# A change to a kernel

A Trainium2 kernel in raw Bass. Each change is traced through the code before it is run; then its result is given, and at the end why.

## The inputs

From the reference program:

~~~python
D_MODEL = 1024
BATCH = 1
SEQ = 512
DEPTH = 2
DEC_BATCH = 8
DEC_SEQ = 8
PAST_LEN = 2048
PAGE_SIZE = 128
HEAD_DIM = 64
A_HEADS = 8
A_KV_HEADS = 2
IDX_HEADS = 8
IDX_DIM = 64
TOPK_MAX = 256
B_HEADS = 8
C_HEADS = 8
C_KV_HEADS = 4
D_FF = 4 * D_MODEL
ROPE_THETA = 10000.0
NORM_EPS = 1e-6
SUBLN_EPS = 1e-5
Q_BLOCK = 128
A_Q_W = A_HEADS * HEAD_DIM
A_KV_W = A_KV_HEADS * HEAD_DIM
IDX_Q_W = IDX_HEADS * IDX_DIM
B_W = B_HEADS * HEAD_DIM
AB_SECTIONS = (A_Q_W, A_KV_W, A_KV_W, IDX_Q_W, IDX_DIM, IDX_HEADS, B_W, B_W, B_W)
AB_IN_W = A_Q_W + 2 * A_KV_W + IDX_Q_W + IDX_DIM + IDX_HEADS + 3 * B_W
AB_OUT_W = A_Q_W + B_W
C_Q_W = C_HEADS * 2 * HEAD_DIM
C_KV_W = C_KV_HEADS * 2 * HEAD_DIM
C_IN_W = C_Q_W + 2 * C_KV_W
kernel_name = 'hybrid_dsa_stickbreak_diffattn_step'
~~~

The reference program's inputs, by name, type and shape:

~~~text
x_prompt: float32 [1, 512, 1024]
x_sample: float32 [8, 8, 1024]
cache_a_k: float32 [1, 160, 128, 2, 64]
cache_a_v: float32 [1, 160, 128, 2, 64]
cache_a_kidx: float32 [1, 160, 128, 64]
cache_b_k: float32 [1, 160, 128, 8, 64]
cache_b_v: float32 [1, 160, 128, 8, 64]
cache_c_k: float32 [1, 160, 128, 4, 128]
cache_c_v: float32 [1, 160, 128, 4, 128]
page_table: int32 [8, 16]
norm_mix_pre: float32 [2, 1024]
norm_mix_post: float32 [2, 1024]
norm_ffn_pre: float32 [2, 1024]
norm_ffn_post: float32 [2, 1024]
w_in_ab: float32 [1, 1024, 2888]
w_out_ab: float32 [1, 1024, 1024]
w_in_c: float32 [1, 1024, 2048]
w_out_c: float32 [1, 1024, 1024]
c_lambda_q1: float32 [1, 64]
c_lambda_k1: float32 [1, 64]
c_lambda_q2: float32 [1, 64]
c_lambda_k2: float32 [1, 64]
c_subln: float32 [1, 128]
w_up: float32 [2, 1024, 4096]
w_down: float32 [2, 4096, 1024]
~~~

## The kernel

This version passes the check below. Parts that the changes do not touch are left out, as marked.

~~~python
import math
from contextlib import ExitStack
import concourse.bass as bass
import numpy as np
from concourse import mybir
F32 = mybir.dt.float32
I32 = mybir.dt.int32
ALU = mybir.AluOpType
ACT = mybir.ActivationFunctionType
AX = mybir.AxisListType
ds = bass.ds
P = 128
D = 1024
KD = D // P
SEQ = 512
NB, NQ = 8, 8
NS = NB * NQ
T = SEQ + NS
TH = T // 2
PAGES = 16
GP = 4
HD = 64
# ... lines 23 to 63 left out
def constants():
# ... lines 65 to 83 left out
    put("strict", np.where(k < q, 0.0, -BIG))
# ... lines 85 to 104 left out
def trunk(nc, x_t, weights, w_v_ab, w_v_c, gains, subln, lambdas, const, pages, kidx, kv_ab, kv_c,
          y_t, ak_t, ik_t, bk_t, v_ab, ck_t, v_c):
    with ExitStack() as ctx:
        def sb(name, width, dt=F32):
            return ctx.enter_context(nc.sbuf_tensor(name, [P, width], dt))
        def sem(name):
            return ctx.enter_context(nc.semaphore(name))
        n_phys = kidx.shape[0]
        cst = sb("cst", CW)
        C = {n: cst[:, COFF[n]:COFF[n] + w] for n, w in CONST}
# ... lines 115 to 121 left out
        arena = sb("arena", 33768)
# ... lines 123 to 135 left out
        sqs0 = sb("sqs", 2 * T)
        sqs = sqs0[:].rearrange("p (s t) -> p s t", s=2)
        rstd = sb("rstd", T)
        rope_t = sqs[:, 0]
        IQ, IK, AQ, AK, BQ, BK = 0, 4, 5, 9, 10, 14
        N_I = IK + 1
        VW = 648
        qk = area(0, 18 * T).rearrange("p (c t) -> p c t", c=18)
        vt0 = 18 * T
        vt = area(vt0, 5 * VW).rearrange("p (t w) -> p t w", t=5)
# ... lines 146 to 150 left out
        qc = area(0, 12 * T).rearrange("p (c t) -> p c t", c=12)
        vc0 = 12 * T
        vtc = area(vc0, 5 * 512).rearrange("p (t w) -> p t w", t=5)
        trc = vc0 + 5 * 512
        wvc = area(RNG0, KD * 512).rearrange("p (k w) -> p k w", k=KD)
        ps = [ctx.enter_context(nc.psum_tensor(f"ps{i}", [P, 1024], F32)) for i in range(4)]
        loads = sem("loads")
        wv_landed = sem("wv_landed")
        w_landed = [sem(f"w_landed{i}") for i in range(RING)]
        w_used = sem("w_used")
        dense_out = sem("dense_out")
        rot_done, rope_done = sem("rot_done"), sem("rope_done")
        rope_read = sem("rope_read")
        sq_ready, sq_used = sem("sq_ready"), sem("sq_used")
        rstd_ready = sem("rstd_ready")
        relu_sq = sem("relu_sq")
        vtok_ready, vtok_out = sem("vtok_ready"), sem("vtok_out")
        ready0 = sem("ready0")
        kidx_landed = sem("kidx_landed")
        kidx_landed_pool = sem("kidx_landed_pool")
        kv_landed = [sem(f"kv_landed{i}") for i in range(KVR)]
        kv_free = sem("kv_free")
        stored = sem("stored")
        h_ready, x_ready = sem("h_ready"), sem("x_ready")
# ... lines 175 to 182 stand in the diff
        for kind in "ABC":
            PH[kind] = {n: sem(f"p{kind}_{n}") for n in
                        ("staged", "q_staged", "qk", "read", "max", "exp", "expo", "soft", "turned", "turn_out", "pv", "out")}
        SM = {}
        for kind in ("ab", "c"):
            SM[kind] = {n: sem(f"s{kind}_{n}") for n in
                        ("staged", "qk", "out_a", "out_b", "max", "prob", "sp1", "sp2", "sp3", "prob_b", "turned",
                         "turn_a", "turn_b", "pv", "weighed", "picked", "done")}
# ... lines 191 to 201 stand in the diff
        PB0 = prompt_buffers(tr0, 0)
        PB1 = prompt_buffers(trc, trc + 7168)
        UNITS_OF = {kind: [(r, i) for r in range(2) for i in range(1 if kind == "I" else 0, 4)] for kind in "IABC"}
        BODIES = {"I": 2, "A": 2, "B": 2, "C": 4}
        LAST_READ = {"A": "read", "B": "expo", "C": "exp"}
        EARLY = "A"
        def pipeline(eng, kind, lag, emit):
            bodies, n = BODIES[kind], 8
            for t in range(n):
                emit(0, t, lambda back, t=t: t >= back)
            with eng.Fori(1, bodies) as it:
                for t in range(n):
                    emit(it, t, lambda back: True)
            for t in range(lag):
                emit(bodies, t, lambda back, t=t: t < back)
        def unit_of(kind, it, t, back):
            u = t - back
            n = 8
            body = it if u >= 0 else it - 1
            r, i = UNITS_OF[kind][u % n]
            return body, r, i, u % n, it * n + (u + 1)
# ... lines 223 to 225 left out
        pt_a = [qk[:, AQ + m, 0:512 if m < 4 else P] for m in range(5)]
# ... lines 227 to 252 left out
        flip, junk, cum = ([area(at + SEL_AT[j], SEL_W[j]) for j in range(4)] for at in (0, tr0, tr0 + SEL_AT[4]))
# ... lines 254 to 260 left out
        def load_index_keys(eng, p, s, h, landed_sem):
            for g in range(PAGES // 2):
                page = eng.value_load(ptab[0:1, ds(p * 2 * PAGES + (s * PAGES + h * 8 + g), 1)] if not isinstance(p, int)
                                      else ptab[0:1, p * 2 * PAGES + s * PAGES + h * 8 + g:p * 2 * PAGES + s * PAGES + h * 8 + g + 1],
                                      min_val=0, max_val=n_phys - 1)
                to = kx[s][64 * h:64 * h + 64, ds(p * 1024 + g * P, P)] if not isinstance(p, int) else \
                    kx[s][64 * h:64 * h + 64, p * 1024 + g * P:p * 1024 + (g + 1) * P]
                eng.dma_start(to, kidx[ds(page, 1)].rearrange("o d t -> (o d) t")).then_inc(landed_sem, 16)
        def load_part(eng, slots, source, width, v, p, freed):
            for e in range(2):
                for g in slots:
                    at = p * 2 * PAGES + (e * PAGES + g * GP)
                    pages_of = [eng.value_load(ptab[0:1, at + pp:at + pp + 1] if isinstance(p, int) else ptab[0:1, ds(at + pp, 1)],
                                               min_val=0, max_val=n_phys - 1) for pp in range(GP)]
                    eng.wait_ge(kv_free, freed + (e * 4 + g))
                    eng.sem_inc(slot_free, 1)
                    for pp, page in enumerate(pages_of):
                        eng.dma_start(kv_ring[:, g, pp * width:(pp + 1) * width],
                                      source[v, ds(page, 1)].rearrange("o p x -> (o p) x")).then_inc(kv_landed[g], 16)
        def load_layer0(eng, slots):
            load_part(eng, slots, kv_ab, 640, 0, 0, 1)
            with eng.Fori(1, NB // 2) as p:
                load_part(eng, slots, kv_ab, 640, 0, p, p * 16 + (1 - 8))
                load_part(eng, slots, kv_ab, 640, 1, p - 1, p * 16 + 1)
            load_part(eng, slots, kv_ab, 640, 1, NB // 2 - 1, 8 * (NB - 1) + 1)
        def load_layer1(eng, slots):
            with eng.Fori(0, NB // 2) as p:
                for v in range(2):
                    load_part(eng, slots, kv_c, 512, v, p, p * 16 + (64 + KVR + v * 8 + 1))
        @block.sync
        def _(sp):
# ... lines 292 to 299 left out
            with sp.Fori(0, NB // 2) as p:
# ... lines 301 to 311 left out
        def _(pool):
            def stream(g0, g1):
                def block(g, slot):
                    pool.wait_ge(w_used, g - (RING - 1))
                    src = weights[g] if isinstance(g, int) else weights[ds(g, 1)].rearrange("o p x -> (o p) x")
                    pool.dma_start(wring[:, slot], src.rearrange("p (k m) -> p k m", k=KD)).then_inc(w_landed[slot], 16)
                rounds = (g1 - g0) // RING
                with pool.Fori(0, rounds) as n:
                    for r in range(RING):
# ... lines 321 to 354 stand in the diff
            for p, h in ((0, 0), (0, 1), (1, 0), (1, 1)):
                load_index_keys(pool, p, 1, h, kidx_landed_pool)
            stream(RING, G_OUT0 + RING)
            for j in range(AK + 1 - AQ):
                pool.wait_ge(rope_read, j + 1)
                x = qk[:, AQ + j]
                pool.tensor_tensor(x, x, C["cos"], ALU.mult)
                pool.tensor_tensor(sqs[:, j % 2], sqs[:, j % 2], C["sin"], ALU.mult)
# ... lines 363 to 378 stand in the diff
            return t[:].rearrange("p (h x) -> p h x", h=2)[:, :, 0:TH]
        def two(ap):
            return ap.rearrange("p (h x) -> p h x", h=2)
        @block.tensor
        def _(pe):
# ... lines 384 to 390 left out
            def output(g, o, gstat, ostat, inp, sub, static, h0=None):
# ... lines 392 to 394 left out
                for b in range(sub):
                    slot = (gstat + b) % RING
                    pe.wait_ge(w_landed[slot], landed(g, gstat, b))
                    for k in range(KD):
                        if h0 is not None:
# ... lines 400 to 404 left out
            def landed(g, gstat, b):
                if isinstance(g, int):
                    return 16 * ((g + b) // RING + 1)
                return g[0] * (g[1] // RING * 16) + 16 * ((gstat + b) // RING + 1)
            def dense(g0, o0, n_out, inp, sub=1, peel=0, after=None, h0=None):
# ... lines 410 to 421 left out
                with pe.Fori(0, rounds) as i:
# ... lines 423 to 427 left out
            def rotate(o0, r0, src):
                def rot(j, jstat, static):
# ... lines 430 to 434 left out
                    for h in range(2):
                        mm = pe.matmul(ps[2][:, h * 512:h * 512 + TH], C["rot"],
                                       src[:, jstat - 1, h * TH:(h + 1) * TH] if static
                                       else src[:, ds(j - 1, 1), h * TH:(h + 1) * TH].rearrange("p o t -> p (o t)"),
# ... lines 439 to 441 left out
            def token_major(v0, w, width, landed_n, after=None):
                pe.wait_ge(wv_landed, landed_n)
                for t in range(5):
                    m = P if t < 4 else NS
                    if t >= 2:
                        pe.wait_ge(vtok_out, v0 + t - 1)
# ... lines 448 to 453 left out
                            mm = pe.matmul(out[0:m, 512:width], hs[:, k, t * P:t * P + m], w[:, k, 512:width],
                                           start=(k == 0), stop=(k == KD - 1))
# ... lines 456 to 499 stand in the diff
                    _, r, i, u, count = unit_of(kind, it, t, 2)
                    pe.wait_ge(ph["soft"], count)
                    if exists(3):
                        pe.wait_ge(ph["turn_out"], count - 1)
                    for s in range(streams):
                        for j in range(i + 1):
                            to = ps[2][:, s * 512 + j * P:s * 512 + (j + 1) * P]
                            p_tile = bufs["s"][:, u % 2, s * 512 + j * P:s * 512 + (j + 1) * P]
                            if kind == "B":
                                mm = pe.transpose(to, p_tile, C["ident"])
                            else:
                                mm = pe.matmul(to, p_tile, bufs["e"][:, u % 2, s * P:(s + 1) * P], start=True, stop=True)
                    mm.then_inc(ph["turned"], 1)
# ... lines 513 to 531 stand in the diff
                        scores(it, t, exists)
                        sums(it, t, exists, 2)
                    else:
# ... lines 535 to 541 stand in the diff
            rotate(O_AB, 0, qk)(N_I, N_I, True)
            pe.wait_ge(wv_landed, 16)
            for k in range(KD):
# ... lines 545 to 550 left out
            for t in range(4):
                pe.transpose(ps[0][:, t * 8:(t + 1) * 8], iw_t[:, t * P:(t + 1) * P], C["ident"][0:8, 0:8])
            pe.matmul(ps[0][:, 512:512 + NS], C["expand"][0:8, :], iw_t[:, SEQ:T], start=True, stop=True).then_inc(iw_a, 1)
            pe.wait_ge(iw_b, 2)
            pe.wait_ge(rope_done, N_I)
            pe.sem_inc(i_add, 2)
            parts = [(ps[0], 0, 512), (ps[0], 512, 512), (ps[1], 0, NS)]
            def clear(first):
                for t, lo, w in parts:
                    mm = pe.matmul(t[:, lo:lo + w], C["zeros"], cst[:, 0:w], start=first, stop=not first)
# ... lines 561 to 564 left out
            with pe.Fori(0, NB // 2) as p:
                for s in range(2):
# ... lines 567 to 569 left out
                    for h in range(2):
                        pe.matmul(ps[2][:, h * 512:(h + 1) * 512], qz_i[:, s], kx[s][:, ds(p * 1024 + h * 512, 512)], start=True, stop=True)
                    pe.matmul(ps[3][:, 0:NS], qz_i[:, s], qk[:, IK, SEQ:T], start=True, stop=True).then_inc(i_qk, 1)
                for s in range(2):
                    pe.wait_ge(i_relu, p * 2 + (s + 1))
                    for (t, lo, w), at in zip(parts, (0, 512, HALF)):
# ... lines 576 to 582 stand in the diff
                if j == 0:
                    pe.wait_ge(dense_out, N_AB)
                if j >= 2:
                    pe.wait_ge(rope_read, j - 1)
                for h in range(2):
                    mm = pe.matmul(ps[j % 2][:, h * 512:h * 512 + TH], C["rot"], qk[:, AQ + j, h * TH:(h + 1) * TH],
                                   start=True, stop=True)
                mm.then_inc(rot_done, 1)
            token_major(0, wv, 640, 16, after=rotate_a)
# ... lines 592 to 598 stand in the diff
                pe.wait_ge(sm["staged"], p + 1)
                for e in range(2):
                    for g in range(5):
                        m = e * 5 + g
                        w = 512 if g < 4 else NS
                        lo = (m % 2) * 512
# ... lines 605 to 607 left out
                        if g < 4:
                            pe.wait_ge(kv_landed[g], before + 64 * (e + 1))
# ... lines 610 to 612 left out
                        else:
                            ka, kb = qk[:, AK, SEQ:T], [qk[:, BK + c, SEQ:T] for c in range(4)]
                            pen = pen_s[:, HALF:IW]
                        for c in range(4):
                            pe.matmul(ps[1][64 * e:64 * e + 64, lo:lo + w], qz_b[:, e, c * 64:(c + 1) * 64], kb[c],
                                      start=(c == 0), stop=(c == 3))
                        mm = pe.matmul(ps[0][64 * e:64 * e + 64, lo:lo + w], qz_a[:, e], ka, start=True, stop=False)
                        if g < 4:
                            mm.then_inc(kv_free, 1)
                        pe.matmul(ps[0][64 * e:64 * e + 64, lo:lo + w], sel_e[:, e, min(g // 2, 1)], pen, start=False,
                                  stop=True).then_inc(sm["qk"], 1)
            def ab_transposes(p):
                sm = SM["ab"]
                for m in range(10):
# ... lines 627 to 636 left out
                    src = s_a if m < 5 else z_b
                    for j in range(4 * n, min(4 * n + 4, 17)):
                        mm = pe.transpose(ps[2][:, (m % 2) * 512 + (j % 4) * P:(m % 2) * 512 + (j % 4 + 1) * P],
                                          src[:, j * P:(j + 1) * P], C["ident"])
# ... lines 641 to 643 left out
            def ab_values(p, before):
                sm = SM["ab"]
                for e in range(2):
                    for t in range(17):
                        if t < 16:
                            g, pp = t // 4, t % 4
                            if pp == 0:
                                pe.wait_ge(kv_landed[g], before + 64 * (e + 1))
                            row = kv_ring[:, g, pp * 640:(pp + 1) * 640]
                        else:
                            row = vt[:, 4, 0:640]
# ... lines 655 to 660 left out
                mm.then_inc(sm["pv"], 1)
# ... lines 662 to 670 left out
            with pe.Fori(1, NB // 2) as p:
# ... lines 672 to 689 left out
            dense(G_C, O_C, N_C, hs, peel=4, after=rotate(O_C, 10, qc), h0=KD * 2)
# ... lines 691 to 693 left out
            pe.wait_ge(vtok_out, 10)
            pe.sem_inc(kv_free, KVR)
            pe.wait_ge(dense_out, O_C + N_C)
            prompt("C", PB1)
            def sample_c(p):
                sm = SM["c"]
                pe.wait_ge(sm["staged"], p + 1)
                for e in range(2):
                    for g in range(5):
                        m = e * 5 + g
                        w = 512 if g < 4 else NS
                        lo = (m % 2) * 512
                        if m >= 2:
                            pe.wait_ge(sm["out_a"], p * 10 + (m - 1))
                        if g < 4:
                            pe.wait_ge(kv_landed[g], p * 256 + (1024 + 64 * (e + 1)))
                            slot = kv_ring[:, g, 0:GP * 512].rearrange("p (n x) -> p n x", n=GP)
                            kc = [slot[:, :, P * c:P * (c + 1)] for c in range(4)]
                        else:
                            kc = [qc[:, 8 + c, SEQ:T] for c in range(4)]
                        for c in range(4):
                            mm = pe.matmul(ps[0][:, lo:lo + w], qz_c[:, e, c * P:(c + 1) * P], kc[c],
# ... lines 716 to 718 left out
                        mm.then_inc(sm["qk"], 1)
                for m in range(10):
# ... lines 721 to 725 left out
                    for j in range(4 * n, min(4 * n + 4, 17)):
                        mm = pe.transpose(ps[2][:, (m % 2) * 512 + (j % 4) * P:(m % 2) * 512 + (j % 4 + 1) * P],
                                          s_c[:, e, j * P:(j + 1) * P], C["ident"])
                    mm.then_inc(sm["turned"], 1)
                for e in range(2):
                    pe.wait_ge(sm["turn_a"], p * 10 + 5 * (e + 1))
                    for t in range(17):
# ... lines 733 to 737 left out
                        else:
                            row = vtc[:, 4, :]
# ... lines 740 to 743 left out
                    mm.then_inc(sm["pv"], 1)
# ... lines 745 to 750 left out
            with pe.Fori(0, NB // 2) as p:
# ... lines 752 to 763 left out
        def _(act):
            def norm(ni, src):
# ... lines 766 to 768 left out
                for k in range(KD):
# ... lines 770 to 773 left out
                    act.activation(sqs[:, k % 2], src[:, k], ACT.Square).then_inc(sq_ready, 1)
# ... lines 775 to 778 left out
            def outputs(g0, o0, n_out, dst, func, sub=1, d0=0):
                per = 4 if sub == 1 else 2
                rounds = n_out // per
                def one(g, o, j, static_j, jreg):
                    act.wait_ge(w_used, g)
                    to = dst[:, d0 + static_j] if jreg is None else dst[:, ds(jreg, 1)].rearrange("p o t -> p (o t)")
                    act.activation(two(to), halves(ps[j % 2]), func).then_inc(dense_out, 1)
                with act.Fori(0, rounds) as i:
                    for j in range(per):
                        one(i * (per * sub) + (g0 + (j + 1) * sub), None, o0 + j, j, i * per + (j + d0))
                for j in range(rounds * per, n_out):
                    one(g0 + (j + 1) * sub, None, o0 + j, j, None)
            def prompt_indexer(bufs):
                ph, units, n = PH["I"], UNITS_OF["I"], len(UNITS_OF["I"])
# ... lines 793 to 799 stand in the diff
                        psv = ps[t % 2][:].rearrange("p (s x) -> p s x", s=2)[:, :, 0:w]
                        act.activation(z, psv, ACT.Relu, scale=SCALE).then_inc(ph["read"], 1)
            def prompt(kind, bufs):
                ph = PH[kind]
                streams = 1 if kind == "C" else 2
                def both(t, w):
                    return t.rearrange("p (s x) -> p s x", s=2)[:, :, 0:w]
                def stage_q(it, r):
                    c = it * 2 + ({"A": AQ, "B": BQ, "C": 0}[kind] + r)
                    src = qc if kind == "C" else qk
                    q = src[:, c, 0:SEQ] if isinstance(c, int) else src[:, ds(c, 1), 0:SEQ].rearrange("p o t -> p (o t)")
                    act.activation(bufs["q"][:, r, 0:512], q, ACT.Copy, scale=SCALE).then_inc(ph["q_staged"], 1)
                def turned_out(it, t, exists):
                    if not exists(2):
                        return
                    _, r, i, u, count = unit_of(kind, it, t, 2)
# ... lines 816 to 822 stand in the diff
                        act.activation(bufs["pt"][:, u % 2, 0:w], ps[2][:, 0:w], ACT.Copy).then_inc(ph["turn_out"], 1)
                if kind == "A":
                    act.wait_ge(sel_done, 1)
                stage_q(0, 0)
                def step(it, t, exists):
                    if kind in EARLY:
                        turned_out(it, t, exists)
# ... lines 830 to 836 stand in the diff
                            act.drain()
                            act.activation(e, e, ACT.Exp, scale=-1.0)
                            act.drain()
                            act.activation(e, e, ACT.Ln, bias=1.0).then_inc(ph["exp"], 1)
                        else:
                            if kind == "C" and exists(2):
                                act.wait_ge(ph["turned"], count - 2)
                            for s in range(2):
                                z = bufs["s"][:, u % 2, s * 512:s * 512 + w]
                                src = z if kind == "A" else ps[u % 2][:, s * 512:s * 512 + w]
                                st = bufs["st"][:, 8 * (u % 2):8 * (u % 2) + 8]
                                op = act.activation(z, src, ACT.Exp, bias=st[:, s:s + 1], accum_out=st[:, 2 + s:3 + s])
                            op.then_inc(ph["exp"], 1)
                    if kind == "B" and exists(1):
                        _, r, i, u, count = unit_of(kind, it, t, 1)
                        act.wait_ge(ph["expo"], count)
                        z = both(bufs["s"][:, u % 2], (i + 1) * P)
                        act.activation(z, z, ACT.Exp).then_inc(ph["soft"], 1)
                    if kind not in EARLY:
                        turned_out(it, t, exists)
                    if exists(0) and t == 1:
                        stage_q(it, 1)
                    if exists(0) and t == 5:
                        stage_q(it + 1, 0)
                pipeline(act, kind, 2, step)
# ... lines 862 to 867 left out
            for j in range(N_I):
                act.wait_ge(w_used, G_AB + j + 1)
                act.activation(two(qk[:, j]), halves(ps[j % 2]), ACT.Copy).then_inc(dense_out, 1)
# ... lines 871 to 874 left out
            with act.Fori(0, NB // 2) as p:
# ... lines 876 to 880 left out
            prompt_indexer(PB0)
            outputs(G_AB + N_I, O_AB + N_I, N_AB - N_I, qk, ACT.Copy, d0=N_I)
            for t in range(5):
                m = P if t < 4 else NS
                act.wait_ge(vtok_ready, t + 1)
                act.activation(vt[0:m, t, 0:640], ps[2 + t % 2][0:m, 0:640], ACT.Copy).then_inc(vtok_out, 1)
# ... lines 887 to 892 left out
            act.dma_start(ak_t, qk[:, AK, :]).then_inc(stored, 16)
            act.dma_start(ik_t, qk[0:64, IK, :]).then_inc(stored, 16)
            act.dma_start(bk_t, qk[:, BK:BK + 4, :]).then_inc(stored, 16)
            act.dma_start(v_ab[0:SEQ, :].rearrange("(t p) w -> p t w", p=P), vt[:, 0:4, 0:640]).then_inc(stored, 16)
            act.dma_start(v_ab[SEQ:T, :], vt[0:NS, 4, 0:640]).then_inc(stored, 16)
            prompt("A", PB0)
            prompt("B", PB0)
            with act.Fori(0, NB // 2) as p:
                sm = SM["ab"]
                act.wait_ge(sm["staged"], p + 1)
                for m in range(10):
                    e, g = m // 5, m % 5
                    w = 512 if g < 4 else NS
                    lo = (m % 2) * 512
                    act.wait_ge(sm["qk"], p * 10 + (m + 1))
                    act.activation(z_b[64 * e:64 * e + 64, g * 512:g * 512 + w], ps[1][64 * e:64 * e + 64, lo:lo + w],
# ... lines 909 to 938 left out
            outputs(G_C, O_C, N_C, qc, ACT.Copy)
            act.wait_ge(rope_done, 22)
            act.wait_ge(vtok_out, 10)
            act.dma_start(ck_t, qc[:, 8:12, :]).then_inc(stored, 16)
            act.dma_start(v_c[0:SEQ, :].rearrange("(t p) w -> p t w", p=P), vtc[:, 0:4, :]).then_inc(stored, 16)
            act.dma_start(v_c[SEQ:T, :], vtc[0:NS, 4, :]).then_inc(stored, 16)
            prompt("C", PB1)
            with act.Fori(0, NB // 2) as p:
                sm = SM["c"]
                act.wait_ge(sm["staged"], p + 1)
                for m in range(10):
                    e, g = m // 5, m % 5
                    w = 512 if g < 4 else NS
                    lo = (m % 2) * 512
                    act.wait_ge(sm["qk"], p * 10 + (m + 1))
                    act.activation(s_c[:, e, g * 512:g * 512 + w], ps[0][:, lo:lo + w], ACT.Copy,
# ... lines 955 to 976 left out
        def _(dve):
# ... lines 978 to 991 left out
            def rotate(n, n0, r0, dst):
                with dve.Fori(0, n) as j:
                    dve.wait_ge(rot_done, j + (r0 + 1))
                    x = dst[:, ds(j + n0, 1)].rearrange("p o t -> p (o t)")
# ... lines 996 to 1000 left out
            def token_major(v0, dst, width):
                for t in range(5):
                    m = P if t < 4 else NS
                    dve.wait_ge(vtok_ready, v0 + t + 1)
                    dve.tensor_copy(dst[0:m, t, 0:width], ps[2 + t % 2][0:m, 0:width]).then_inc(vtok_out, 1)
            def square(layer, n0):
                with dve.Fori(0, N_UP) as j:
                    dve.wait_ge(dense_out, j + (n0 + 1))
                    u = U[:, ds(j, 1)].rearrange("p o t -> p (o t)")
                    dve.tensor_tensor(u, u, u, ALU.mult).then_inc(relu_sq, 1)
# ... lines 1011 to 1025 stand in the diff
                        dve.wait_ge(ph["read"], it * n + (t + 1))
                        acc = pen_p[:, OFF[i]:OFF[i] + w]
                        for s in range(2):
                            wcol = vt[:, i, ds(it * 4 + (640 + 2 * r + s), 1)]
                            op = dve.scalar_tensor_tensor(acc, bufs["s"][:, t % 2, s * 512:s * 512 + w], wcol, acc, ALU.mult, ALU.add)
                            if s == 0:
                                dve.drain()
                        op.then_inc(ph["soft"], 1)
# ... lines 1034 to 1039 stand in the diff
                def maxima(it, t, exists):
                    if not exists(0):
                        return
# ... lines 1043 to 1049 stand in the diff
                        z = both(bufs["s"][:, u % 2], 0, w)
                        dve.tensor_tensor(z, both(ps[u % 2][:], 0, w),
                                          pen_p[:, OFF[i]:OFF[i] + w].unsqueeze(1).broadcast_to([P, 2, w]),
# ... lines 1053 to 1060 left out
                def scales(it, t, exists):
                    if not exists(1):
                        return
                    _, r, i, u, count = unit_of(kind, it, t, 1)
                    w = (i + 1) * P
                    st = bufs["st"][:, 8 * (u % 2):8 * (u % 2) + 8]
                    dve.wait_ge(ph["exp"], count)
                    if kind == "B":
# ... lines 1069 to 1077 left out
                        if exists(3):
                            dve.wait_ge(ph["turned"], count - 2)
                        dve.tensor_tensor(both(bufs["s"][:, u % 2], 0, w), z, e, ALU.subtract).then_inc(ph["expo"], 1)
                    else:
                        dve.reciprocal(st[:, 4:6], st[:, 2:4])
                        dve.drain()
                        if exists(3):
                            dve.wait_ge(ph["turned"], count - 2)
                        diag = bufs["e"][:, u % 2]
                        if kind == "A":
                            for s in range(2):
                                op = dve.tensor_scalar(diag[:, s * P:(s + 1) * P], C["ident"], st[:, 4 + s:5 + s], None, ALU.mult)
                        else:
                            dve.scalar_tensor_tensor(st[:, 6:7], st[:, 5:6], small[:, 3:4], st[:, 2:3], ALU.mult, ALU.mult)
                            op = dve.tensor_scalar(diag[:, 0:P], C["ident"], st[:, 4:5], None, ALU.mult)
                            dve.drain()
                            z0, z1 = (bufs["s"][:, u % 2, s * 512:s * 512 + w] for s in range(2))
                            op = dve.scalar_tensor_tensor(z0, z1, st[:, 6:7], z0, ALU.mult, ALU.add)
                        op.then_inc(ph["soft"], 1)
                def outputs_out(it, t, exists, back):
# ... lines 1098 to 1104 stand in the diff
                        hs[:, ds(chunk, 1), i * P:(i + 1) * P].rearrange("p o t -> p (o t)")
                    dve.tensor_copy(to, ps[3][:, at:at + P]).then_inc(ph["out"], 1)
                def step(it, t, exists):
                    if kind in EARLY:
                        scales(it, t, exists)
                        maxima(it, t, exists)
                        outputs_out(it, t, exists, 3)
                    else:
                        if kind != "B":
                            maxima(it, t, exists)
                        scales(it, t, exists)
                        outputs_out(it, t, exists, 4)
                pipeline(dve, kind, 3 if kind in EARLY else 4, step)
# ... lines 1118 to 1121 left out
            dve.sem_inc(ready0, 1)
# ... lines 1123 to 1130 left out
            dve.sem_inc(lam_sum, 1)
# ... lines 1132 to 1140 left out
            rotate(N_I, 0, 0, qk)
            dve.memset(vt[64:128, 4, :], 0.0)
# ... lines 1143 to 1148 left out
            dve.tensor_copy(vt[:, 0:4, 640:648], ps[0][:, 0:32].rearrange("p (t h) -> p t h", t=4))
            dve.tensor_tensor(w2, ps[0][:, 512:512 + NS], C["qmask"], ALU.mult).then_inc(iw_b, 1)
            dve.drain()
            with dve.Fori(0, NB // 2) as p:
                for s in range(2):
                    b = p * 2 + s
                    dve.wait_ge(i_add, b + 1)
                    for half in range(2):
                        to = qz_i[64 * half:64 * half + 64, s, 64 * half:64 * half + 64].rearrange("p (c o q) -> p c o q", c=4, o=2)
                        for o in range(2):
                            dve.tensor_copy(to[:, :, o, :], qk[64 * o:64 * o + 64, IQ:IQ + 4, ds(b * NQ + SEQ, NQ)])
                    dve.memset(wz[:, s], 0.0)
                    dve.drain()
                    dve.tensor_copy(wz[0:64, s, ds(b * 16, 8)], w2[0:64, ds(b * 8, 8)])
                    dve.tensor_copy(wz[64:128, s, ds(b * 16 + 8, 8)], w2[64:128, ds(b * 8, 8)])
                    dve.drain()
                    dve.sem_inc(i_staged, 1)
# ... lines 1166 to 1168 left out
            prompt_indexer(PB0)
            scores = [pen_s] + [pen_p[:, OFF[i]:OFF[i] + (i + 1) * P] for i in range(1, 4)]
            swap = [i ^ 8 for i in range(32)]
            def count(src, scalar, op, out=junk):
                for j in range(4):
                    x = scalar if isinstance(scalar, float) else scalar[:, j:j + 1]
                    dve.tensor_scalar(out[j], src[j], x, None, op, ALU.add, accum_out=cnt[:, j:j + 1])
# ... lines 1176 to 1178 left out
            def search_round():
                count(flip, cand_i.bitcast(F32), ALU.is_ge)
# ... lines 1181 to 1189 left out
            count(scores, 0.0, ALU.is_ge)
# ... lines 1191 to 1206 left out
            with dve.Fori(0, 6):
                for _ in range(5):
# ... lines 1209 to 1211 left out
            count(scores, thr_b, ALU.is_gt)
# ... lines 1213 to 1216 left out
            count(scores, thr_b, ALU.is_equal, out=flip)
# ... lines 1218 to 1227 left out
            dve.drain()
            for j in range(4):
                dve.tensor_scalar(scores[j], flip[j], -1.0, BIG, ALU.add, ALU.mult)
# ... lines 1231 to 1240 stand in the diff
            dve.memset(qz0[:, 0:1024], 0.0)
            dve.memset(s_a[:, KN:KPAD], 0.0)
            dve.memset(z_b[:, KN:KPAD], 0.0)
            dve.drain()
            sm = SM["ab"]
            def at(start, n):
                return slice(start, start + n) if isinstance(start, int) else ds(start, n)
            def ab_softmax(p):
                for e in range(2):
                    tok = at(p * 16 + (e * NQ + SEQ), NQ)
                    for o in range(2):
                        rows = slice(64 * o, 64 * o + 64)
                        dve.tensor_copy(qz_a[rows, e, 32 * o:32 * o + 32].rearrange("p (c q) -> p c q", c=4), qk[rows, AQ:AQ + 4, tok])
                        dve.tensor_copy(qz_b[rows, e, 0:320].rearrange("p (c x) -> p c x", c=4)[:, :, 8 * o:8 * o + 8],
                                        qk[rows, BQ:BQ + 4, tok])
                    for h in range(2):
                        col = at(p * 32 + (e * 16 + h * 8), 8)
                        dve.tensor_copy(sel_e[:, e, h].rearrange("p (x q) -> p x q", q=8),
                                        C["ident"][:, col].unsqueeze(1).broadcast_to([P, 8, 8]))
                dve.drain()
                dve.sem_inc(sm["staged"], 1)
                for m in range(10):
                    e, g = m // 5, m % 5
                    w = 512 if g < 4 else NS
                    lo = (m % 2) * 512
                    dve.wait_ge(sm["qk"], p * 10 + (m + 1))
                    dve.tensor_scalar(s_a[64 * e:64 * e + 64, g * 512:g * 512 + w], ps[0][64 * e:64 * e + 64, lo:lo + w],
                                      SCALE, None, ALU.mult).then_inc(sm["out_a"], 1)
                dve.wait_ge(sm["out_b"], p * 10 + 10)
                for e in range(2):
                    rows = slice(64 * e, 64 * e + 64)
                    dve.tensor_tensor(z_b[rows, KEYS:KN], z_b[rows, KEYS:KN], C["mask_b"][rows, at(p * 128 + e * 64, NS)], ALU.add)
                dve.drain()
                dve.sem_inc(sm["sp1"], 1)
# ... lines 1275 to 1282 left out
            def ab_weigh(p):
                dve.wait_ge(sm["pv"], p + 1)
# ... lines 1285 to 1289 left out
                dve.sem_inc(sm["weighed"], 1)
# ... lines 1291 to 1298 left out
            def ab_out(p):
                dve.wait_ge(sm["picked"], p + 1)
                for e in range(2):
                    dve.tensor_copy(hs[:, 0:4, at(p * 16 + (SEQ + 8 * e), 8)],
                                    ps[0][:, 32 * e:32 * e + 32].rearrange("p (c q) -> p c q", c=4))
                dve.tensor_copy(hs[:, 4:8, at(p * 16 + SEQ, 16)], ps[1][:, 0:64].rearrange("p (c q) -> p c q", c=4)).then_inc(sm["done"], 1)
# ... lines 1305 to 1307 left out
            with dve.Fori(1, NB // 2) as p:
# ... lines 1309 to 1323 left out
            rotate(12, 0, 10, qc)
            dve.memset(vtc[64:128, 4, :], 0.0)
            token_major(5, vtc, 512)
            dve.drain()
            prompt("C", PB1)
# ... lines 1329 to 1333 left out
            with dve.Fori(0, NB // 2) as p:
                for e in range(2):
                    tok = ds(p * 16 + (e * NQ + SEQ), NQ)
                    for o in range(2):
                        rows = slice(64 * o, 64 * o + 64)
# ... lines 1339 to 1342 left out
                dve.sem_inc(sm["staged"], 1)
# ... lines 1344 to 1357 left out
                for e in range(2):
                    dve.wait_ge(sm["pv"], p * 2 + (e + 1))
# ... lines 1360 to 1372 left out
def kernel(x_prompt, x_sample, cache_a_k, cache_a_v, cache_a_kidx, cache_b_k, cache_b_v, cache_c_k, cache_c_v,
# ... lines 1374 to 1426 left out
    rows = [(ak_n.T, (2, HD)), (v_n[:, :P], (2, HD)), (ik_n.T, (HD,)), (tokens(bk_n), (8, HD)), (v_n[:, P:], (8, HD)),
            (tokens(ck_n), (4, 2 * HD)), (vc_n, (4, 2 * HD))]
    prompt = [np.ascontiguousarray(a[:SEQ]).reshape(1, 1, SEQ, *s) for a, s in rows]
# ... lines 1430 to 1432 left out
~~~

## The check

Each version is built for the chip and then run in the instruction-level simulator with its race detector on. The run must end, and the outputs must be finite and agree with the reference within bounds. A version can fail by a data race, a semaphore race, a deadlock, NaN or inf, wrong values, a read of memory that it has not written, or a refusal by the build. The simulator fills memory that was never written with NaN and refuses most reads of bytes that still belong to an earlier tile. The race detector takes semaphore waits and drains, with what follows from them, as order. Queue order serves between TensorE's matmuls and transposes, except in the row-tile case below; on another engine it does not order a compute instruction's write after an earlier compute instruction's read, whatever the distance. It also counts as data races, when nothing orders them, two engines on one PSUM bank and 32-partition quadrant, reads included; two matmuls from different row tiles of one tiling mode into one bank and quadrant; and two Pool instructions in which different Q7 cores both read or both write the same 16 partitions, the cores being counted from each operand's start partition. A wait on an engine's compute instruction covers its earlier compute instructions. Most reads of SBUF or PSUM bytes last written under another tensor's name are refused, padding included.

## Change 1, to the kernel above

~~~diff
--- before.py
+++ after.py
@@ -175,8 +175,8 @@
         sub_sq, sub_stat, sub_rstd, sub_done = sem("sub_sq"), sem("sub_stat"), sem("sub_rstd"), sem("sub_done")
         lam_sum, lam_exp = sem("lam_sum"), sem("lam_exp")
         sel_done = sem("sel_done")
+        pen_ready = sem("pen_ready")
         slot_free = sem("slot_free")
-        pool_cleared = sem("pool_cleared")
         iw_a, iw_b = sem("iw_a"), sem("iw_b")
         i_staged, i_qk, i_relu, i_add = sem("i_staged"), sem("i_qk"), sem("i_relu"), sem("i_add")
         PH = {"I": {n: sem(f"pI_{n}") for n in ("staged", "qk", "read", "soft")}}
@@ -191,11 +191,10 @@
         def prompt_buffers(start, turned):
             o = {}
             at = start
-            for name, w in (("q", 1024), ("k", 2048), ("s", 2048), ("e", 2048)):
+            for name, w in (("q", 1024), ("s", 2048), ("e", 2048)):
                 o[name] = area(at, w).rearrange("p (r x) -> p r x", r=2)
                 at += w
             o["pt"] = area(turned, 2048).rearrange("p (r x) -> p r x", r=2)
-            o["v"] = sqs0[:, 0:1024].rearrange("p (r x) -> p r x", r=2)
             o["st"] = small[:, 32:48]
             assert at <= RNG0
             return o
@@ -321,34 +320,6 @@
                         block(n * RING + (g0 + r), (g0 + r) % RING)
                 for g in range(g0 + rounds * RING, g1):
                     block(g, g % RING)
-            def stage(kind, bufs):
-                ph = PH[kind]
-                src, vw = (qc, vtc) if kind == "C" else (qk, vt)
-                def chunk(it, r):
-                    kc, v0 = (it * 2 + (BK + r), it * 256 + (r * P + P)) if kind == "B" else (it + 8, it * P)
-                    if isinstance(it, int):
-                        v0, k_in = slice(v0, v0 + P), src[:, kc, 0:SEQ]
-                    else:
-                        v0, k_in = ds(v0, P), src[:, ds(kc, 1), 0:SEQ].rearrange("p o t -> p (o t)")
-                    pool.tensor_copy(bufs["v"][:, r].rearrange("p (t x) -> p t x", t=4), vw[:, 0:4, v0])
-                    for s in range(2):
-                        pool.drain()
-                        pool.tensor_copy(bufs["k"][64 * s:64 * s + 64, r, s * 512:(s + 1) * 512], k_in[64 * s:64 * s + 64])
-                    pool.drain()
-                    pool.sem_inc(ph["staged"], 1)
-                for r in range(2):
-                    chunk(0, r)
-                with pool.Fori(1, BODIES[kind]) as it:
-                    for r in range(2):
-                        pool.wait_ge(ph["pv"], it * 8 + (4 * r - 4))
-                        pool.sem_inc(slot_free, 1)
-                        chunk(it, r)
-            def clear_keys(bufs, slots):
-                for r in range(slots):
-                    pool.memset(bufs["k"][64:128, r, 0:512], 0.0)
-                    pool.drain()
-                    pool.memset(bufs["k"][0:64, r, 512:1024], 0.0)
-                    pool.drain()
             for r in range(RING):
                 pool.dma_start(wring[:, r], weights[r].rearrange("p (k m) -> p k m", k=KD)).then_inc(w_landed[r], 16)
             pool.wait_ge(loads, 96)
@@ -363,16 +334,8 @@
                 pool.drain()
                 pool.tensor_tensor(x, x, sqs[:, j % 2], ALU.add).then_inc(rope_done, 1)
                 pool.drain()
-            pool.wait_ge(sel_done, 1)
-            clear_keys(PB0, 2)
-            pool.sem_inc(pool_cleared, 1)
-            pool.wait_ge(PH["A"]["qk"], 16)
-            stage("B", PB0)
             load_layer0(pool, (2, 3))
             stream(G_OUT0 + RING, G_OUT1 + RING)
-            pool.wait_ge(vtok_out, 10)
-            clear_keys(PB1, 2)
-            stage("C", PB1)
             load_layer1(pool, (2, 3))
             stream(G_OUT1 + RING, G_ALL)
         def halves(t):
@@ -456,44 +419,47 @@
                     mm.then_inc(vtok_ready, 1)
                     if after:
                         after(t)
-            def prompt_indexer(bufs):
+            def prompt_indexer():
                 ph, units, n = PH["I"], UNITS_OF["I"], len(UNITS_OF["I"])
-                with pe.Fori(0, BODIES["I"]) as it:
-                    pe.wait_ge(ph["staged"], it + 1)
+                for it in range(BODIES["I"]):
                     for t in range(n):
                         r, i = units[t]
                         w = (i + 1) * P
-                        if t >= 2:
+                        if it * n + t >= 2:
                             pe.wait_ge(ph["read"], it * n + (t - 1))
                         for s in range(2):
-                            mm = pe.matmul(ps[t % 2][:, s * 512:s * 512 + w], bufs["q"][:, r, i * P:(i + 1) * P],
-                                           bufs["k"][:, 0, s * 512:s * 512 + w], start=True, stop=True)
-                        mm.then_inc(ph["qk"], 1)
-            def prompt(kind, bufs, v_static=None, before=None):
+                            rows = slice(64 * s, 64 * s + 64)
+                            pe.matmul(ps[t % 2][:, s * 512:s * 512 + w], qk[rows, IQ + 2 * it + r, i * P:(i + 1) * P],
+                                      qk[rows, IK, 0:w], start=True, stop=True).then_inc(ph["qk"], 1)
+            def prompt(kind, bufs, before=None):
                 ph = PH[kind]
                 streams = 1 if kind == "C" else 2
+                src, values = (qc, vtc) if kind == "C" else (qk, vt)
                 if before:
                     pe.wait_ge(PH[before]["out"], 8 * BODIES[before])
-                if kind == "A":
-                    pe.wait_ge(ph["staged"], 1)
+                def key_chunk(body, r):
+                    return {"A": AK, "B": BK + 2 * body + r, "C": 8 + body}[kind]
+                def value_column(body, r):
+                    return {"A": 0, "B": P + (2 * body + r) * P, "C": body * P}[kind]
                 def scores(it, t, exists):
                     if not exists(0):
                         return
-                    _, r, i, u, count = unit_of(kind, it, t, 0)
+                    body, r, i, u, count = unit_of(kind, it, t, 0)
                     w = (i + 1) * P
                     if i == 0:
                         pe.wait_ge(ph["q_staged"], it * 2 + (r + 1))
-                        if kind != "A":
-                            pe.wait_ge(ph["staged"], it * 2 + (r + 1))
                     if exists(2):
                         pe.wait_ge(ph[LAST_READ[kind]], count - 2)
-                    kslot = 0 if kind == "A" else r
                     for s in range(2):
-                        mm = pe.matmul(ps[u % 2][:, s * 512:s * 512 + w], bufs["q"][:, r, i * P:(i + 1) * P],
-                                       bufs["k"][:, kslot, s * 512:s * 512 + w], start=True, stop=(kind != "B"))
-                        if kind == "B":
-                            mm = pe.matmul(ps[u % 2][:, s * 512 + i * P:s * 512 + w], C["ident"], C["strict"], start=False, stop=True)
-                    mm.then_inc(ph["qk"], 1)
+                        rows = slice(64 * s, 64 * s + 64)
+                        mm = pe.matmul(ps[u % 2][:, s * 512:s * 512 + w], bufs["q"][rows, r, i * P:(i + 1) * P],
+                                       src[rows, key_chunk(body, r), 0:w], start=True, stop=(kind != "B"))
+                        if kind != "B":
+                            mm.then_inc(ph["qk"], 1)
+                    if kind == "B":
+                        for s in range(2):
+                            pe.matmul(ps[u % 2][:, s * 512 + i * P:s * 512 + w], C["ident"], C["strict"],
+                                      start=False, stop=True).then_inc(ph["qk"], 1)
                 def transposes(it, t, exists):
                     if not exists(2):
                         return
@@ -513,19 +479,20 @@
                 def sums(it, t, exists, back):
                     if not exists(back):
                         return
-                    _, r, i, u, count = unit_of(kind, it, t, back)
+                    body, r, i, u, count = unit_of(kind, it, t, back)
                     pe.wait_ge(ph["turn_out"], count)
                     if exists(back + 2):
                         pe.wait_ge(ph["out"], count - 2)
                     at = (u % 2) * 512
-                    for s in range(streams):
-                        for j in range(i + 1):
+                    for j in range(i + 1):
+                        for s in range(streams):
                             lo, m = (0, P) if kind == "C" else (64 * s, 64)
-                            v = v_static[:, j, lo:lo + m] if v_static is not None else \
-                                bufs["v"][:, r, j * P + lo:j * P + lo + m]
-                            mm = pe.matmul(ps[3][lo:lo + m, at:at + P], v, bufs["pt"][:, u % 2, s * 512 + j * P:s * 512 + (j + 1) * P],
+                            v0 = value_column(body, r) + lo
+                            mm = pe.matmul(ps[3][lo:lo + m, at:at + P], values[:, j, v0:v0 + m],
+                                           bufs["pt"][:, u % 2, s * 512 + j * P:s * 512 + (j + 1) * P],
                                            start=(j == 0), stop=(j == i))
-                    mm.then_inc(ph["pv"], 1)
+                            if j == i:
+                                mm.then_inc(ph["pv"], 1)
                 def step(it, t, exists):
                     if kind in EARLY:
                         transposes(it, t, exists)
@@ -535,7 +502,10 @@
                         scores(it, t, exists)
                         transposes(it, t, exists)
                         sums(it, t, exists, 3)
-                pipeline(pe, kind, 2 if kind in EARLY else 3, step)
+                lag = 2 if kind in EARLY else 3
+                units = 8 * BODIES[kind]
+                for n in range(units + lag):
+                    step(n // 8, n % 8, lambda back, n=n: 0 <= n - back < units)
             pe.wait_ge(loads, 96)
             norm_stats(0)
             dense(G_AB, O_AB, N_I, hs, peel=N_I, after=rotate(O_AB, 0, qk), h0=0)
@@ -576,7 +546,8 @@
                         mm = pe.matmul(t[:, lo:lo + w], wz[:, s], relu_s[:, s, at:at + w], start=False, stop=False)
                     mm.then_inc(i_add, 1)
             clear(False).then_inc(i_add, 1)
-            prompt_indexer(PB0)
+            pe.wait_ge(pen_ready, 1)
+            prompt_indexer()
             pe.wait_ge(PH["I"]["read"], len(UNITS_OF["I"]) * BODIES["I"])
             dense(G_AB + N_I, O_AB + N_I, N_AB - N_I, hs, peel=1)
             def rotate_a(j):
@@ -592,7 +563,7 @@
             pe.wait_ge(vtok_out, 5)
             pe.sem_inc(kv_free, KVR)
             pe.wait_ge(rope_read, 5)
-            prompt("A", PB0, v_static=vt)
+            prompt("A", PB0)
             prompt("B", PB0, before="A")
             def ab_scores(p, before):
                 sm = SM["ab"]
@@ -793,7 +764,7 @@
                 with act.Fori(0, BODIES["I"]) as it:
                     for t in range(n):
                         w = (units[t][1] + 1) * P
-                        act.wait_ge(ph["qk"], it * n + (t + 1))
+                        act.wait_ge(ph["qk"], it * (2 * n) + 2 * (t + 1))
                         if t >= 2:
                             act.wait_ge(ph["soft"], it * n + (t - 1))
                         z = bufs["s"][:, t % 2].rearrange("p (s x) -> p s x", s=2)[:, :, 0:w]
@@ -816,7 +787,7 @@
                     w = (i + 1) * P
                     act.wait_ge(ph["turned"], count)
                     if exists(4):
-                        act.wait_ge(ph["pv"], count - 2)
+                        act.wait_ge(ph["pv"], it * (8 * streams) + streams * (t - 3))
                     if streams == 2:
                         act.activation(both(bufs["pt"][:, u % 2], w), both(ps[2][:], w), ACT.Copy).then_inc(ph["turn_out"], 1)
                     else:
@@ -830,7 +801,10 @@
                     if exists(0):
                         _, r, i, u, count = unit_of(kind, it, t, 0)
                         w = (i + 1) * P
-                        act.wait_ge(ph["qk" if kind == "B" else "max"], count)
+                        if kind == "B":
+                            act.wait_ge(ph["qk"], it * 16 + 2 * (t + 1))
+                        else:
+                            act.wait_ge(ph["max"], count)
                         if kind == "B":
                             e = both(bufs["e"][:, u % 2], w)
                             act.activation(e, both(ps[u % 2][:], w), ACT.Abs)
@@ -1011,15 +985,8 @@
             def prompt_indexer(bufs):
                 ph, units, n = PH["I"], UNITS_OF["I"], len(UNITS_OF["I"])
                 dve.drain()
-                dve.memset(bufs["k"][64:128, 0, 0:512], 0.0)
-                dve.memset(bufs["k"][0:64, 0, 512:1024], 0.0)
-                dve.tensor_copy(bufs["k"][0:64, 0, 0:512], qk[0:64, IK, 0:SEQ])
-                dve.tensor_copy(bufs["k"][64:128, 0, 512:1024], qk[64:128, IK, 0:SEQ])
+                dve.sem_inc(pen_ready, 1)
                 with dve.Fori(0, BODIES["I"]) as it:
-                    for r in range(2):
-                        dve.tensor_copy(bufs["q"][:, r, 0:512], qk[:, ds(it * 2 + (IQ + r), 1), 0:SEQ].rearrange("p o t -> p (o t)"))
-                    dve.drain()
-                    dve.sem_inc(ph["staged"], 1)
                     for t in range(n):
                         r, i = units[t]
                         w = (i + 1) * P
@@ -1034,6 +1001,7 @@
                         dve.drain()
             def prompt(kind, bufs):
                 ph = PH[kind]
+                streams = 1 if kind == "C" else 2
                 out0 = {"A": 0, "B": 4, "C": 0}[kind]
                 def both(t, lo, hi):
                     return t.rearrange("p (s x) -> p s x", s=2)[:, :, lo:hi]
@@ -1043,7 +1011,7 @@
                     _, r, i, u, count = unit_of(kind, it, t, 0)
                     w = (i + 1) * P
                     st = bufs["st"][:, 8 * (u % 2):8 * (u % 2) + 8]
-                    dve.wait_ge(ph["qk"], count)
+                    dve.wait_ge(ph["qk"], it * 16 + 2 * (t + 1))
                     if kind == "A":
                         if exists(2):
                             dve.wait_ge(ph["turned"], count - 2)
@@ -1098,7 +1066,7 @@
                     if not exists(back):
                         return
                     body, r, i, u, count = unit_of(kind, it, t, back)
-                    dve.wait_ge(ph["pv"], count)
+                    dve.wait_ge(ph["pv"], it * (8 * streams) + streams * (t - back + 1))
                     at = (u % 2) * 512
                     chunk = body * 2 + (out0 + r)
                     to = hs[:, chunk, i * P:(i + 1) * P] if isinstance(chunk, int) else \
@@ -1231,10 +1199,6 @@
             dve.drain()
             dve.sem_inc(sel_done, 1)
             dve.wait_ge(rope_done, 10)
-            dve.wait_ge(pool_cleared, 1)
-            for s in range(2):
-                op = dve.tensor_copy(PB0["k"][64 * s:64 * s + 64, 0, s * 512:(s + 1) * 512], qk[64 * s:64 * s + 64, AK, 0:SEQ])
-            op.then_inc(PH["A"]["staged"], 1)
             prompt("A", PB0)
             prompt("B", PB0)
             dve.wait_ge(stored, 80)
~~~

### Trace

1. The diff, in order.
- Semaphores: `pen_ready` added, `pool_cleared` removed.
- `prompt_buffers`: "k" and "v" dropped, so "s" moves from start+3072 to start+1024 and "e" from start+5120 to start+3072.
- Pool: `stage` and `clear_keys` removed, with the waits on `sel_done`, A `qk` 16, `vtok_out` 10 and `pv`.
- PE indexer: unrolled; 64-row operands straight from qk; `qk` incremented twice per unit; the `staged` wait removed.
- PE prompt: keys and values from qk/qc and vt/vtc; two `qk` increments per unit; `pv` incremented once per stream; loops unrolled.
- PE call sites: `pe.wait_ge(pen_ready, 1)` added.
- ACT: the `qk` and `pv` wait values rescaled.
- DVE: indexer copies and the `staged` increment removed, `pen_ready` added; `qk` and `pv` waits rescaled; the A key copies removed.

2. Are the contents the same? Old "k" held rows 64s..64s+63 in columns of stream s and zeros elsewhere, so score s was q rows times k rows of that half. The new `qk[rows, ...]` with matching `bufs["q"][rows, ...]` gives the same sum. Key chunks are A 9, as DVE's removed copy had it, and B 14+2*body+r, C 8+body, as `kc` gave. Value columns are B 128+(2*body+r)*128 and C body*128, as `v0` gave. Indexer chunks IQ+2*it+r run 0..3. The values match.

3. Do the row tiles share a bank? Stream s=0 (rows 0-63) writes columns 0-511 of a 1024-wide fp32 tensor, one 2 KiB bank; s=1 (rows 64-127) writes the other. Each row tile keeps its own bank. For B, the strict matmuls use 128 rows, a different tiling mode, and add after the starts. In `sums`, interleaved streams land on partitions 0-63 and 64-127. The Trainium skill's PSUM page puts a zero region at bank × quadrants written, so one start does not clear the other's group.

4. Do the counts agree? DVE prompt at it=1, t=0 waits `qk` 18, which is nine units of two. ACT `pv` for A at it=1, t=0 waits 16-6=10, five units; the old count-2 was 8-1-2=5. In the epilogue it=2, t=1 the value is 32-4=28, which is 14 units, where the old wait gave 14. DVE `pv` at it=2, t=2, back=3 waits 32, the full total; C with one stream gives the same total, 32. ACT's indexer at it=1, t=0 waits 12+2=14, seven units. PE's exists lambda at n=16 gives exists(2) true and exists(0) false, as the old epilogue did.

5. Can a `qk` wait of 2 be met by unit 0's first matmul and unit 1's first one, since a unit's two matmuls come from different row tiles? The Trainium skill's TensorE page says MATMULs finish in program order. The check says a wait on a compute instruction covers the engine's earlier compute instructions, but exempts two matmuls from different row tiles of one tiling mode into one bank and quadrant from queue order. This leaves a little doubt and no certain fault.

6. Prompt A lost its `staged` wait. PE still waits `q_staged`, which ACT increments after `act.wait_ge(sel_done, 1)` and after it starts the store of `qk[:, AK]`; the rope wait for that store would lie in lines 887 to 892, left out. Values need `vtok_out` 5, waited on by PE. For C, ACT waits `rope_done` 22 before staging q and PE waits `vtok_out` 10 first. `pen_ready` is raised by DVE after a drain, so the indexer's overwrite of ps[0] and ps[1] has an order like the old one at its start.

7. Pool's ring loads start earlier, but `load_part` still waits `kv_free`: slots 2 and 3 need 3 and 4, which PE's `sem_inc(kv_free, KVR)` supplies after `vtok_out` 5. That order closes the early load as far as the printed lines show.

8. What did the removed indexer `staged` order besides staging? It was incremented by DVE at the head of each body, so PE could not begin body 1, nor ACT read its scores, until DVE had finished body 0. The buffer passed on is `bufs["s"][:, t % 2]`: ACT writes it, DVE reads it in `scalar_tensor_tensor` and increments `soft`. ACT's protection is
`if t >= 2: act.wait_ge(ph["soft"], it * n + (t - 1))`,
with n=6 units per body, and this test is still on t rather than it*n+t.

9. Body 0 by hand. t=0 and 1 have no earlier user in this phase. t=2 waits `soft` 1, t=3 waits 2, t=4 waits 3, t=5 waits 4. DVE unit 4 reads slot 0 and raises `soft` to 5; unit 5 reads slot 1 and raises it to 6.

10. Body 1, t=0 (unit 6): ACT writes slot 0 again. It waits only `qk` 14. Does that imply `soft` 5? PE's unit 6 waits `ph["read"]` at 6+(0-1)=5, an ACT increment after ACT's unit 4. ACT's latest `soft` wait was 4, covering DVE unit 3. PE waits on DVE only through `pen_ready`, once before the phase. Nothing makes ACT's write of unit 6 follow DVE's read of unit 4.

11. t=1 (unit 7): ACT writes slot 1 after `qk` 16, and PE waited `read` 6. DVE unit 5's read of slot 1 needs `soft` 6, which no line waits for. At t=2 the wait is `soft` 7, and order returns. So two units at the body seam are open. The old code closed them: `staged` 2 came from DVE after its trailing `dve.drain()`, and PE's matmuls, hence `qk`, followed it.

12. Does the new place of "s" matter? junk at tr0 is written only after DVE has waited for every `read`, and flip at 0 overwrites IQ after every `qk`. Both follow PE's reads, so no further conflict shows.

13. The row-tile count of step 5 is only a doubt. The seam of steps 10 and 11 lacks an order on every schedule: ACT writes SBUF bytes DVE may still read. The detector goes by order, so it should report this even if timing happens to keep the numbers right. The forecast is a data race on `bufs["s"]` between the ACT Relu of the second indexer body and DVE's accumulation from the first.

Verdict before the run: it fails with a data race (chance of passing: 4 in 100).

### Result

The version failed with a data race.

~~~text
RaceCondition: Single-core race (core 0)
WRITE(arena) without proper synchronization with prior op READ(arena) which is DVE instruction #110, but this WRITE is only synchronized with DVE instructions through #109.
Prior Instruction I-10395 : DVE TensorScalarPtr out=[dt.float32@arena_set+15080:[[33768, 128], [1, 384]]] in=[dt.float32@arena_set+17000:[[33768, 128], [1, 384]], dt.float32@arena_set:R[DVE_tmp_10400][[33768, 128], [1, 1]], dt.float32@arena_set+15080:[[33768, 128], [1, 384]]] op0=AluOpType.mult reverse0=False op1=AluOpType.add reverse1=False apply_transpose=False is_tensor_scalar_addr=False is_scalar_tensor_tensor=True is_tensor_tensor_scan=False negate_second_output=False 
Current Instruction I-8815 : ACT Activation wait:S[pI_qk]>=R[Activation_tmp_8812] out=[dt.float32@arena_set+17000:[[33768, 128], [512, 2], [1, 256]]] in=[dt.float32@ps0_set:[[1024, 128], [512, 2], [1, 256]], 0, 0.125, 0] func=ActivationFunctionType.Relu  update:S[pI_read]++1
Prior Instruction Traceback:
  File 
~~~

## Trying a fix

Steps 8 to 11 found this fault. The current write is ACT's Relu of unit 6 at arena+17000, 256 wide, waiting only on `pI_qk`; the prior read is DVE instruction #110, unit 4, 384 wide. A repair can supply `soft` 5 and 6 at the seam, without a negative wait in body 0.

~~~diff
--- before.py
+++ after.py
@@ -762,9 +762,9 @@
             def prompt_indexer(bufs):
                 ph, units, n = PH["I"], UNITS_OF["I"], len(UNITS_OF["I"])
-                with act.Fori(0, BODIES["I"]) as it:
+                for it in range(BODIES["I"]):
                     for t in range(n):
                         w = (units[t][1] + 1) * P
                         act.wait_ge(ph["qk"], it * (2 * n) + 2 * (t + 1))
-                        if t >= 2:
+                        if it * n + t >= 2:
                             act.wait_ge(ph["soft"], it * n + (t - 1))
                         z = bufs["s"][:, t % 2].rearrange("p (s x) -> p s x", s=2)[:, :, 0:w]
~~~

With the ACT loop unrolled, unit 6 waits `soft` 5 and unit 7 waits `soft` 6, so both overwrites follow DVE's reads; units 0 and 1 still wait for nothing. DVE reaches those counts from `read` 5 and 6, already raised, so no deadlock arises. The other pipelines test `exists` across bodies. The risk is a hidden fault in the later row-tiled prompts: their `qk` counts, the strict matmuls of B, or the interleaved sums, none yet reached. Chance of passing: 66 in 100.

The patched version passed the check.

The run confirms that `soft` 5 and 6 at the seam close the race and that no later fault stops the check; the patched version was not run on a chip. The patch cures the fault and adds no order beyond the two missing waits. It gives up ACT's `Fori` in the indexer for unrolled code. The forecast's "units 0 and 1 still wait for nothing" is false: both wait for `qk`, 2 and 4.

## Why change 1 failed

The rule, from the check and the message, is that a write must be ordered after the other engine's earlier read, by a wait of its own or through a chain of waits. Before the change the same guard was safe: DVE incremented `staged` for body 1 after its trailing drain, and PE waited for it before the matmuls that ACT waits for. The Trainium skill's architecture page calls unsynchronized concurrent access a real hazard, so a chip could accumulate wrong indexer scores; how often is not run.

The trace in hindsight. The forecast of a data race was right, and step 10 decided it. Step 11's second pair, on slot 1, is a real fault that the message does not reach, and the patched version closes it too. Step 5's doubt about counting `qk` across row tiles is settled for the checker, since the patched version keeps those counts. Step 6 leaned on left-out lines 887 to 892, and step 7 on the left-out value of `KVR`.

To carry over. When a change deletes a handshake at the head of a loop body, check each double-buffer wait guarded by `t >= 2` within the body at the first two units of each later body, and name the wait, or the chain of waits, that now orders the writer after the other engine's last reads.
